# A change to a kernel

A Trainium2 kernel in raw Bass. Each change is traced through the code before it is run; then its result is given, and at the end why.

## The inputs

From the reference program:

~~~python
D_MODEL = 1024
BATCH = 1
SEQ = 512
DEPTH = 2
N_MIXERS = 2
N_LAYERS_A = (DEPTH + 1) // 2
N_LAYERS_B = DEPTH // 2
FOX_HEADS = 16
FOX_HEAD_DIM = D_MODEL // FOX_HEADS
Q_BLOCK = 128
FOX_IN = 4 * D_MODEL + FOX_HEADS
RET_HEADS = 4
RET_QK_DIM = D_MODEL // RET_HEADS
RET_V_DIM = 2 * D_MODEL // RET_HEADS
RET_CHUNK = 128
RET_IN = 2 * RET_HEADS * RET_QK_DIM + 2 * RET_HEADS * RET_V_DIM
N_GROUPS = 4
EXPERTS_PER_GROUP = 8
N_EXPERTS = N_GROUPS * EXPERTS_PER_GROUP
TOP_K = 2
EXPERT_FF = D_MODEL // 2
MOE_BLOCK = 128
EPS = 1e-6
NEG_INF = -1e30
ROPE_BASE = 10000.0
F32 = jnp.float32
GRID_W = 64
CTX_LEN = 256
ROPE_THETA = 10000.0
NORM_EPS = 1e-6
HEAD_DIM = 64
A_HEADS = 8
A_KV_HEADS = 2
A_WINDOW = 128
A_BLOCK = 128
B_HEADS = 8
B_Q_LORA = 384
B_KV_LORA = 256
B_NOPE = 64
B_ROPE = 32
B_V = 64
B_BLOCK = 128
C_HEADS = 16
C_KH = 8
C_KW = 16
A_WIDTH = A_HEADS * HEAD_DIM
A_KV_WIDTH = A_KV_HEADS * HEAD_DIM
B_WIDTH = B_HEADS * B_V
AB_MIX = A_WIDTH + B_WIDTH
def setup_inputs(seed=0):
    out = dict(first_inputs(seed))
    for name, value in second_inputs(seed + 1).items():
        if name != "x":
            out[name + "_2"] = value
    return out
def setup_inputs(seed=0):
    import zlib
    import numpy as np
    out = dict(_drawn_inputs(seed))
    spreads = {}
    factors = {'ret_gn_gain': 5.112,
     'norm_mix': 3.351,
     'router_group_b': 4.847,
     'router_expert_b': 5.041,
     'norm_final': 2.852,
     'ctx_2': 2.843,
     'ada_b_2': 7.329,
     'norm_g_2': 8.0,
     'a_sink_2': 8.0,
     'b_q_norm_g_2': 8.0,
     'b_w_uq_2': 4.763,
     'b_kv_norm_g_2': 8.0,
     'c_rpb_2': 7.887}
    for name, (base, spread) in spreads.items():
        noise = np.random.default_rng([zlib.crc32(name.encode()), seed]).standard_normal(out[name].shape)
        drawn = base * np.exp(spread * noise) if base else spread * noise
        out[name] = __import__('jax').numpy.asarray(drawn.astype(out[name].dtype))
    for name, factor in factors.items():
        out[name] = (out[name] * factor).astype(out[name].dtype)
    return out
~~~

## The kernel

This version passes the check below. Parts that the changes do not touch are left out, as marked.

~~~python
from contextlib import ExitStack
import numpy as np
import concourse.bass as bass
from concourse import mybir
F32 = mybir.dt.float32
U32 = mybir.dt.uint32
ALU = mybir.AluOpType
ACT = mybir.ActivationFunctionType
AXX = mybir.AxisListType.X
P = 128
D = 1024
KC = D // P
SEQ, CTX = 512, 256
NT, NCT = SEQ // P, CTX // P
NTA = NT + NCT
BANK = 512
# ... lines 17 to 21 left out
NE = N_GROUPS * PER_GROUP
NR = N_GROUPS + NE
FF = 512
BR = 64
# ... lines 26 to 30 left out
B_QK = B_NOPE + B_ROPE
# ... lines 32 to 34 left out
LATE = 2
C_ID, C_CAUSAL, C_ANTI, C_ONES, C_BEFORE = 0, 128, 256, 384, 512
C_IOTA, C_BASE, C_WIN = 640, 672, 704
C_COSA, C_SINA, C_COSB, C_SINB = 768, 896, 1024, 1088
# ... lines 39 to 45 stand in the diff
    i, j = np.arange(P)[:, None], np.arange(P)[None, :]
# ... lines 47 to 66 left out
        for at, fn in ((at_cos, np.cos), (at_sin, np.sin)):
            c[:, at:at + NT * 2 * n] = fn(ang).astype(f).reshape(NT, P, 2 * n).transpose(1, 0, 2).reshape(P, -1)
    half = RET_DK // 2
# ... lines 70 to 75 left out
def vectors(inputs):
    def columns(x):
        x = np.asarray(x)
# ... lines 79 to 85 stand in the diff
    v[:, V_END + 48:] = np.asarray(inputs["a_sink_2"])[0]
# ... lines 87 to 90 left out
    at = GRID - 1 - n // 2
    wide[:, :, at:at + n] = rpb
    return np.stack([wide[:, :, GRID - 1 - q:2 * GRID - 1 - q] for q in range(GRID)], 1)
def build(nc, io):
    ctx = ExitStack()
    with ctx:
# ... lines 97 to 99 left out
        def sem(name):
            if name not in sems:
                sems[name] = ctx.enter_context(nc.semaphore(name))
            return sems[name]
        def dram(name, shape):
            return nc.dram_tensor(name, shape, F32, kind="Internal").ap()
        H = sb("H", [P, NT, D])
        HC = sb("HC", [P, NCT, D])
        XT = sb("XT", [P, KC, NTA * P])
        ring = sb("ring", [P, RING, SLOT])
        cst = sb("cst", [P, C_ALL])
        cols = sb("cols", [P, P])
        modc = sb("modc", [P, 2, 24, 2])
        amod = sb("amod", [P, 2, KC, 2])
# ... lines 114 to 119 left out
        s2 = rt[:, 10, 0:64].rearrange("p (a b) -> p a b", a=4)
# ... lines 121 to 129 left out
        arena = sb("arena", [P, arena_f])
# ... lines 131 to 134 left out
        ident = cst[:, C_ID:C_ID + P]
        ones = cst[:, C_ONES:C_ONES + P]
        def bank(i, n=BANK, p=P):
            return psum[0:p, i * BANK:i * BANK + n]
# ... lines 139 to 148 left out
            def __init__(self, name):
                self.sem, self.n = sem(name), 0
# ... lines 151 to 154 left out
            def then(self, eng, ins):
                self.on(ins)
                eng.wait_ge(self.sem, self.n)
        dve_step = Count("dve_step")
# ... lines 159 to 183 left out
        timeline = []
# ... lines 185 to 187 left out
            def __init__(self, tag):
                self.tag, self.earlier = tag, [x for x in stages if self.kind and x.kind == self.kind]
                self.slack = {}
                stages.append(self)
                timeline.append(self)
# ... lines 193 to 195 left out
            def s(self, name):
                return sem(f"{self.kind or self.tag}_{name}")
            def at(self, name):
                return sum(x.totals().get(name, 0) for x in self.earlier)
            def till(self, name, k):
                return self.s(name), self.at(name) + k
# ... lines 202 to 259 left out
            dve.tensor_tensor(y, y, y0, ALU.mult).then_inc(stage.s("rstd"), 1)
# ... lines 261 to 269 left out
            def totals(self):
                return dict(squares=1, inv=1, root=1, rstd=1, rows_a=len(range(0, self.tiles, self.side)),
                            rows_v=self.tiles - len(range(0, self.tiles, self.side)),
                            turned=self.chunks, out_a=len(range(0, self.chunks, self.side)))
# ... lines 274 to 313 left out
        QUARTERS = (0, 0), (0, 1), (1, 0), (1, 1)
        class RawNorm(Stage):
            kind = "norm"
            shift = None
            def __init__(self, tag, gain, shift=None, diag=0):
                super().__init__(tag)
                self.gain, self.shift = gain, shift
# ... lines 321 to 334 stand in the diff
                for g in range(2):
# ... lines 336 to 342 left out
                for g in range(2):
                    pe.wait_ge(self.s("rstd"), self.at("rstd") + g + 1)
                    pe.wait_ge(self.s("rows_a"), self.at("rows_a") + 3 + g)
                    pe.matmul(bank(2 + g, 2 * P), ones, self.DIAG[:, g, :], start=True, stop=True).then_inc(self.s("spread"), 1)
            def take_turned(self, act):
# ... lines 348 to 367 stand in the diff
                    dve.tensor_tensor(self.DIAG[:, g, :].rearrange("p (t n) -> p t n", t=2), ident.unsqueeze(1).broadcast_to([P, 2, P]),
                                      r[:, 2 * g:2 * g + 2].unsqueeze(2).broadcast_to([P, 2, P]), ALU.mult).then_inc(self.s("rstd"), 1)
            def scale_columns(self, dve):
                for n, (g, h) in enumerate(QUARTERS):
# ... lines 372 to 384 stand in the diff
                    i = act.activation(self.junks[0], H[:, t, :], ACT.Square, accum_out=st[:, 0, t:t + 1])
                    if t < even[-1]:
                        act_step.then(act, i)
                i.then_inc(self.s("squares"), 1)
# ... lines 389 to 416 left out
        class Products(Stage):
            kind = "products"
            def totals(self):
# ... lines 420 to 429 stand in the diff
                self.jobs, self.count, self.banks, self.holder, self.width = [], {"v": 0, "a": 0, "p": 0}, 0, {}, width
                self.fills = 0
# ... lines 432 to 454 left out
            def taken(self, eng, j):
                eng.wait_ge(self.s("taken_" + j["eng"]), self.at("taken_" + j["eng"]) + j["k"])
# ... lines 457 to 466 left out
            def all_taken(self, eng):
                for who in "va":
                    eng.wait_ge(self.s("taken_" + who), self.at("taken_" + who) + self.count[who])
            def drains(self, eng, who, first=0, last=None):
                for j in self.jobs[first:last]:
                    if j["eng"] == who:
# ... lines 473 to 483 left out
                        j["take"](eng, [bank(b) for b in j["banks"]]).then_inc(self.s("taken_" + who), 1)
            def pool_sums(self, pool):
                if self.count["p"]:
# ... lines 487 to 492 stand in the diff
            def pool(self, pool):
                self.drains(pool, "p")
        def mm_T(u, at, k, n, cols_, x, tok, ntok, weights=Weights):
# ... lines 496 to 502 left out
        def mm_R(u, at, k, n, c0, width, x, t, weights=Weights):
# ... lines 504 to 517 left out
        def copy_out(side, dst, scale=None):
# ... lines 519 to 529 left out
            def take(eng, ps):
                return eng.activation(dst, ps[0][:, 0:dst.free_size()], func)
# ... lines 532 to 545 left out
        class Sevens:
            P1, U2, U3 = (XT[:, a:a + 2, SEQ:SEQ + 2 * P] for a in (2, 4, 6))
            def __init__(self, S, T1, T2, halves=None, split=()):
                self.S, self.T1, self.T2, self.split = S, T1, T2, split
                self.halves = halves or (XT[:, 0:4], XT[:, 4:8])
# ... lines 551 to 555 left out
            def token_sum(self, n):
                X, (S1, S2, S3, S4) = self.quarter, self.S
# ... lines 558 to 564 stand in the diff
                return Weights.view(u, 0, KC, 512)[:, 4 * h:4 * h + 4, 256 * m:256 * (m + 1)]
# ... lines 566 to 580 left out
            def fill(self, A, B, tokens_first, onto=False):
                def fill(pe, ps):
                    for i in range(2):
                        for c in range(4):
                            x, w = (A[:, c, i * P:(i + 1) * P], B[:, c, :]) if tokens_first else (B[:, c, i * P:(i + 1) * P], A[:, c, :])
                            m = pe.matmul(ps[0][:, 2 * P * i:2 * P * (i + 1)], x, w, start=(not onto and i == 0 and c == 0), stop=(c == 3),
# ... lines 587 to 593 stand in the diff
                was = lambda *names: [last[n] for n in names if n in last]
                def added(dst, src, plus):
                    return lambda dve: dve.tensor_tensor(dst, src, plus, ALU.add) if scale is None else \
                        dve.scalar_tensor_tensor(dst, src, scale, plus, ALU.mult, ALU.add)
# ... lines 598 to 605 stand in the diff
                def taker(s, m, plus):
# ... lines 607 to 614 stand in the diff
                    return take
# ... lines 616 to 619 left out
                        def take(act, ps):
                            for dst, part in out(s, m):
                                i = act.activation(dst, dst, func)
                            return i
# ... lines 624 to 663 left out
        def turned_whole(dst):
            return lambda s, m: [(dst[:, 2 * m:2 * m + 2, 256 * s:256 * (s + 1)], lambda x: x)]
        class OutProj(Stage):
            kind = "outproj"
            def totals(self):
                return dict(diag=len(self.gates()), spread=len(self.gates()), gate=len(self.gates()), filled=2 * self.tiles,
                            added=2 * self.tiles, summed=0 if self.layer is None else 2 * self.tiles)
# ... lines 671 to 684 left out
            def row(self, t):
                return H[:, t, :] if t < NT else HC[:, t - NT, :]
# ... lines 687 to 735 left out
                    pool.tensor_tensor(dst, self.tmp[:, n % 2, :], dst, ALU.add).then_inc(self.s("summed"), 1)
# ... lines 737 to 768 left out
            def totals(self):
                return dict(scored=self.units, max=self.units, exp=self.units, norm=self.units,
                            turned=self.first[-1], pt=self.first[-1], weighed=self.units // 2,
                            out=len(self.pairs), bias0=16 * self.heads * self.table,
                            bias1=16 * self.heads * self.table, banded=self.heads * self.table)
# ... lines 774 to 882 left out
                dve.tensor_scalar(p, p, sm[:, 2, n:n + 1], None, ALU.mult).then_inc(self.s("norm"), 1)
# ... lines 884 to 898 left out
                dve.tensor_scalar(p, p, sm[:, 2, n:n + 1], None, ALU.mult).then_inc(self.s("norm"), 1)
# ... lines 900 to 905 left out
            def diagonals(dve, ps):
                for c in range(KC):
                    i = dve.tensor_scalar(DIAG[:, c, :], ident, modc[:, layer, 16 + c, 0:1], None, ALU.mult)
                return i
# ... lines 910 to 1340 left out
            def __init__(self, tag, on=(1, 6, 7)):
                super().__init__(tag, width=len(on), on=on)
# ... lines 1343 to 1347 left out
            def __init__(self, tag, counts):
                super().__init__(tag)
                self.counts = counts
            def totals(self):
                return self.counts
        class LaneHeads(Stage):
            kind = "attend"
            def totals(self):
                return dict(scored=16, max=16, exp=16, norm=16, turned=16, pt=16, weighed=16, out=8)
# ... lines 1357 to 1396 left out
                dve.tensor_scalar(rows[:, 1, :], HC[:, 1, :], s2[:, 3, 1:2], None, ALU.mult).then_inc(self.norm.s("rows_v"), 1)
# ... lines 1398 to 1416 left out
        class ContextMixing(ContextLane):
# ... lines 1418 to 1432 left out
                def unit(c0, n=256):
                    return CW.add((0, KC, n, w[:, c0:c0 + n]))
# ... lines 1435 to 1529 left out
                    dve.tensor_scalar(self.CQ[t], self.CQ[t], s2[:, 3, 4 + t:5 + t], None, ALU.mult).then_inc(self.lora.s("rows_v"), 1)
# ... lines 1531 to 1534 left out
                        dve.tensor_scalar(dst, src, gain, None, ALU.mult).then_inc(self.lora.s("out_v"), 1)
# ... lines 1536 to 1618 left out
                    dve.tensor_tensor(x, x, inv.unsqueeze(2).broadcast_to([P, NCT, CTX]), ALU.mult).then_inc(self.heads.s("norm"), 1)
# ... lines 1620 to 1694 left out
            def dve(self, dve, e, part):
                if part:
# ... lines 1697 to 1708 left out
                    if e == 27:
                        dve.wait_ge(self.s("kept"), 16 * 4)
# ... lines 1711 to 1716 stand in the diff
                act.dma_start(context_z, self.ZT).then_inc(self.s("kept"), 16)
            def stored(self, act):
                act.wait_ge(self.s("kept"), 16 * 7)
        class ContextValues(ContextLane):
            W0 = ContextLane.W0
            ZT, GATE, DIAG = region(W0, KC, CTX), region(W0 + 2048, D), region(W0 + 3072, KC, P)
            TMP, ROWS, JUNK = region(W0 + 4096, 2, 256), region(W0 + 4608, NCT, D), region(W0 + 6656, D)
# ... lines 1724 to 1738 left out
                        def take(dve, ps, q=q, t=t):
                            at, tmp = slice(256 * q, 256 * (q + 1)), self.TMP[:, t, :]
                            dve_step.then(dve, dve.tensor_tensor(tmp, ps[0][:, 0:256], self.GATE[:, at], ALU.mult))
                            return dve.tensor_tensor(HC[:, t, at], tmp, HC[:, t, at], ALU.add)
# ... lines 1743 to 1784 left out
                    act.dma_start(HC[:, 0, :], io["norm_final"].partition_broadcast(P)).then_inc(sem("second_gain"), 16)
# ... lines 1786 to 1789 left out
            def dve(self, dve, e, part):
                if not part:
                    return
                if e == self.FIRST:
                    for c in range(KC):
                        i = dve.tensor_scalar(self.DIAG[:, c, :], ident, modc[:, 0, 16 + c, 1:2], None, ALU.mult)
                    i.then_inc(self.s("diag"), 1)
# ... lines 1797 to 1801 left out
# ... lines 1802 to 1807 stand in the diff
            def stored(self, act):
                act.wait_ge(self.s("kept"), 32)
        class Experts(Stage):
# ... lines 1811 to 1813 left out
# ... lines 1814 to 1819 stand in the diff
                self.l, self.after, self.route = layer, after, route
# ... lines 1821 to 1837 left out
# ... lines 1838 to 1843 stand in the diff
                return sem(f"{self.tag if name[:2] == 'x_' else self.kind}_{name}")
            def totals(self):
                slots = {f"ready{s}": 16 * sum(1 for v in range(3 * NE) if self.slot(v) == s) for s in range(self.SLOTS)}
                return dict(slots, gated=NE, upped=NE, downed=NE, turned=NE // 2, ht=NE, y=NE, xt=NE // 2, h=NE,
                            h_turned=NE, silu=NE, rows0=16 * (NE // 4 - 1), rows1=16 * NE // 4, stored0=16 * (NE - LATE) // 2, stored1=16 * (NE - LATE) // 2,
# ... lines 1849 to 1906 left out
            def stored(self, e):
                name = f"stored{e % 2}"
                return self.s(name), self.at(name) + 16 * (e // 2 + 1)
# ... lines 1910 to 1938 left out
            def pe(self, pe):
# ... lines 1940 to 1951 left out
                for e in range(NE):
# ... lines 1953 to 1959 left out
                    if e == 0:
# ... lines 1961 to 1978 stand in the diff
                        with pe.If(n > j):
                            pe.wait_ge(self.s("x_rows"), 16 * (j + 1))
                            pe.wait_ge(*self.summed(NT))
# ... lines 1982 to 1998 left out
            def weigh_late(self, pe):
                for t in range(NT):
# ... lines 2001 to 2010 stand in the diff
                                              self.route.LATE_GATE[:, t, e:e + 1], ALU.is_equal, ALU.mult)
                i.then_inc(self.s("late_placed"), 1)
            def lay_late(self, dve):
# ... lines 2014 to 2020 stand in the diff
# ... lines 2021 to 2027 left out
            def summed(self, n):
                return self.s("summed"), self.at("summed") + n
# ... lines 2030 to 2033 left out
            def take_ht(self, dve):
                return dve.tensor_copy(self.HT, bank(4, 4 * BR).rearrange("p (c t) -> p c t", c=4))
# ... lines 2036 to 2042 left out
            def dve(self, dve):
                for e in range(NE):
                    dve.wait_ge(self.s("silu"), self.at("silu") + e + 1)
                    self.hidden(dve).then_inc(self.s("h"), 1)
                    if e % 2 and e < NE - 1:
                        m = e // 2 + 1
# ... lines 2049 to 2056 stand in the diff
                    if e == NE - LATE - 2:
# ... lines 2058 to 2073 left out
            def act(self, act):
                def result(e):
                    act.wait_ge(self.s("downed"), self.at("downed") + e + 1)
                    if e >= 2:
                        act.wait_ge(*self.stored(e - 2))
                    act.activation(self.Y[e % 2], bank(5), ACT.Copy).then_inc(self.s("y"), 1)
# ... lines 2080 to 2091 stand in the diff
                    act.wait_ge(*self.stored(NE - LATE - 2 + half))
                    act.activation(self.Y[half], bank(self.LATE_BANKS[half]), ACT.Copy).then_inc(self.s("y"), 1)
# ... lines 2094 to 2139 left out
        class CombineNorm(RawNorm):
            JUNK = region(3 * NT * D, D)
            def __init__(self, tag, experts):
                super().__init__(tag, gain_cols(V_MIX + KC), diag=2 * NT * D)
                self.experts, self.lane = experts, experts.lane
                self.slack = {(e, other): 1 for e in ("pe", "dve", "act") for other in ("pe", "dve", "act")}
            def totals(self):
                return dict(super().totals(), squares=NT)
# ... lines 2148 to 2157 left out
            def dve(self, dve):
                ms, t_, y, r = (st[:, j, 0:NT] for j in range(4))
                dve.wait_ge(self.s("squares"), self.at("squares") + NT)
                dve_step.then(dve, dve.tensor_scalar(ms, ms, 1.0 / D, EPS, ALU.mult, ALU.add))
                root_of(dve, ms, y, t_, r)
# ... lines 2163 to 2213 stand in the diff
                self.half, self.z, self.c, self.nc_, self.tmp, self.QT, self.KT = half, z, c, nc_, tmp, QT, KT
                self.us, self.lead = (), 0
            def ds(self, name):
                return sem(f"decay_{name}")
            def sp(self, sp):
                for u in self.us:
                    Weights.load(sp, u)
                if not self.half:
# ... lines 2222 to 2230 stand in the diff
                    g = 8 * self.half + h
                    pool.dma_start(self.QT[64:65, h, :], self.c[g:g + 1, :]).then_inc(self.ds("laid"), 16)
                    pool.dma_start(self.KT[65:66, h, :], self.nc_[g:g + 1, :]).then_inc(self.ds("laid"), 16)
                if self.half:
                    route_weights(pool, 0)
                pool.wait_ge(self.ds("laid"), 16 * 16 * (self.half + 1))
# ... lines 2237 to 2270 left out
        class FetchingProducts(Products):
            pairs = ()
            norms = None
            def pool(self, pool):
                if self.norms:
# ... lines 2276 to 2285 stand in the diff
        def gain_cols(at):
            return lambda c: cols[:, at + c:at + c + 1]
# ... lines 2288 to 2308 left out
        def fox():
            QT, KT = region(12288, 8, SEQ), region(16384, 8, SEQ)
            V, GT = region(20480, NT, 512), region(22528, 4, SEQ)
            c, nc_, z, tmp = (region(24576 + 512 * i, SEQ) for i in range(4))
            bf = rt[:, 11, 16:17]
            norm = FirstNorm("n0", gain_cols(V_MIX))
            norm.slack = {(e, other): 1 for e in ("pe", "act", "dve", "pool") for other in done}
            w = io["fox_w_in"][0]
# ... lines 2317 to 2322 stand in the diff
            sevens = Sevens(quads[0:4], quads[4], quads[5])
            for g in range(2):
                p = FoxProducts(f"fox{g}", g, z, c, nc_, tmp, QT, KT)
                us, ms = [], []
# ... lines 2327 to 2383 left out
            def totals(self):
                return dict(scored=NT, decayed=NT, weighed=NT, squares=1, inv=1, root=1, rstd=1, normed=NT, gated=NT, turned=4, laid=2)
            def __init__(self, tag, h, inner, lead, first):
                super().__init__(tag)
                self.h, self.inner, self.lead, self.first = h, inner, lead, first
# ... lines 2389 to 2420 left out
                dve.tensor_copy(st[:, 0, 0:NT], R_MV[:, :, 1]).then_inc(self.s("squares"), 1)
# ... lines 2422 to 2449 left out
        def retention():
# ... lines 2451 to 2472 left out
            for h in range(RET_H):
# ... lines 2474 to 2482 left out
                use_units(p, *(u for u in (*qk, m0, uv, m1, ug, m2) if u is not None))
# ... lines 2484 to 2490 stand in the diff
                    sevens.begin(p).weight_sums(uv)
# ... lines 2492 to 2527 left out
                o = RouteProj("ro3", 1, u, 4, R_YT, **where) if last else OutProj(f"ro{h}", u, 4, R_YT, NT, **where)
# ... lines 2529 to 2535 stand in the diff
            if ctx_too:
                p.job(eng, mm_T(us, at, k, n, cs, x, SEQ, CTX), take_of(dst[:, SEQ:SEQ + CTX]), units=(us,),
                      release=(1,) if release else ())
        ZT_A, ZT_B = region(9216, 4, SEQ), region(24000, 4, SEQ)
        def mixer_a():
            QT, KT = region(12288, 8, SEQ), region(18432, 2, SEQ)
            V, ZT = region(19968, NTA, P), ZT_A
            QR, KR, TMP = region(0, NT, 512), region(2048, NT, P), region(2560, 4, 256)
# ... lines 2544 to 2550 left out
            uz = Weights.add((0, KC, 512, w[:, 768:1280]))
# ... lines 2552 to 2558 stand in the diff
                    pend.pop(0)()
            def turn_pairs(dve, s, m, sums, plus):
# ... lines 2561 to 2571 left out
                dve.tensor_tensor(dst[:, :, :, :, 0], tmp[0], tmp[1], ALU.subtract)
# ... lines 2573 to 2578 stand in the diff
                def later(t=t):
                    def take(eng, ps):
# ... lines 2581 to 2589 left out
            for t in range(NT):
# ... lines 2591 to 2599 left out
                def later(t=t, kr=kr, made=made):
                    def take(act, ps):
                        for g in range(2):
                            i = act.activation(KT[0:DH, g, t * P:(t + 1) * P], ps[0][g * DH:(g + 1) * DH, 0:P], ACT.Copy)
                        return i
# ... lines 2605 to 2613 stand in the diff
            def scores(h, i):
# ... lines 2615 to 2624 left out
            def __init__(self, tag, p, sides):
                super().__init__(tag)
                self.p, self.sides = p, sides
                self.items = [(k, t) for k in range(2) for t in range(NT)]
# ... lines 2629 to 2760 left out
                            def take(eng, ps):
                                src = ps[0][0:B_QK, :].rearrange("p (h t) -> p h t", h=4)
                                return eng.activation(dst[0:B_QK, :, t * P:(t + 1) * P], src, ACT.Copy, scale=sc or 1.0)
# ... lines 2764 to 2901 left out
~~~

## The check

Each version is built for the chip and then run in the instruction-level simulator with its race detector on. The run must end, and the outputs must be finite and agree with the reference within bounds. A version can fail by a data race, a semaphore race, a deadlock, NaN or inf, wrong values, a read of memory that it has not written, or a refusal by the build. The simulator fills memory that was never written with NaN and refuses most reads of bytes that still belong to an earlier tile.

## Change 1, to the kernel above

~~~diff
--- before.py
+++ after.py
@@ -39,7 +39,7 @@
 C_SLOT, C_TOKEN, C_VALUE, C_NONE = 1152, 1216, 1224, 1232
 C_ALL = 1240
 V_MIX, V_FFN, V_NG, V_C, V_CC, V_GN, V_BQ, V_BKV, V_FP = 0, 16, 32, 48, 56, 64, 80, 83, 88
-V_END = 104
+V_NF, V_END, V_GA = 104, 112, 112
 def constants():
     f = np.float32
     c = np.zeros((P, C_ALL), f)
@@ -79,7 +79,7 @@
         return x.reshape(-1, P).T
     v = np.zeros((P, V_END + 56), np.float32)
     for at, name in ((V_MIX, "norm_mix"), (V_FFN, "norm_ffn"), (V_NG, "norm_g_2"), (V_C, "c_2"), (V_CC, "c_ctx_2"),
-                     (V_GN, "ret_gn_gain"), (V_BQ, "b_q_norm_g_2"), (V_BKV, "b_kv_norm_g_2"), (V_END, "ada_b_2")):
+                     (V_GN, "ret_gn_gain"), (V_BQ, "b_q_norm_g_2"), (V_BKV, "b_kv_norm_g_2"), (V_NF, "norm_final"), (V_END, "ada_b_2")):
         x = columns(inputs[name])
         v[:, at:at + x.shape[1]] = x
     v[:, V_FP:V_FP + 2 * KC] = np.asarray(inputs["norm_ffn"]).reshape(2, P, KC).transpose(1, 0, 2).reshape(P, -1)
@@ -321,14 +321,14 @@
                 self.DIAG = region(diag, 2, 2 * P)
                 self.junks = region(diag + 1024, D), region(diag + 2048, D)
             def totals(self):
-                return dict(squares=1, turned=8, rows_a=8, rstd=2, spread=2, out_v=4, out_a=4 if self.shift else 0)
+                return dict(squares=1, turned=8, rows_a=8, rstd=2, spread=2, out_v=5 if self.shift else 4, out_a=3 if self.shift else 0)
             def row(self, t):
                 return H[:, t, :]
             def rows_there(self, pe, g):
                 pass
             def quarters(self):
-                name = "out_a" if self.shift else "out_v"
-                return [(self.s(name), self.at(name) + n + 1) for n in range(4)]
+                names = [("out_a", n + 1) for n in range(3)] + [("out_v", 5)] if self.shift else [("out_v", n + 1) for n in range(4)]
+                return [(self.s(name), self.at(name) + n) for name, n in names]
             def x(self, h, g):
                 return XT[:, 4 * h:4 * h + 4, 2 * P * g:2 * P * (g + 1)]
             def pe(self, pe):
@@ -348,20 +348,16 @@
                 for n in range(8):
                     g, j = divmod(n, 4)
                     act.wait_ge(self.s("turned"), self.at("turned") + n + 1)
-                    if self.shift:
-                        i = act.activation(XT[:, 2 * j:2 * j + 2, 2 * P * g:2 * P * (g + 1)],
-                                           bank(n).rearrange("p (c n) -> p c n", c=2), ACT.Copy)
-                    else:
-                        for c in (2 * j, 2 * j + 1):
-                            i = act.activation(XT[:, c, 2 * P * g:2 * P * (g + 1)], bank(n)[:, c % 2 * 2 * P:(c % 2 + 1) * 2 * P],
-                                               ACT.Copy, scale=self.gain(c))
+                    for c in (2 * j, 2 * j + 1):
+                        i = act.activation(XT[:, c, 2 * P * g:2 * P * (g + 1)], bank(n)[:, c % 2 * 2 * P:(c % 2 + 1) * 2 * P],
+                                           ACT.Copy, scale=self.gain(c))
                     i.then_inc(self.s("rows_a"), 1)
             def add_shift(self, act):
-                for n, (g, h) in enumerate(QUARTERS):
+                for n, (g, h) in enumerate(QUARTERS[:3]):
                     act.wait_ge(self.s("out_v"), self.at("out_v") + n + 1)
                     for c in range(4 * h, 4 * h + 4):
                         x = XT[:, c, 2 * P * g:2 * P * (g + 1)]
-                        i = act.activation(x, x, ACT.Identity, bias=self.shift(c))
+                        i = act.activation(x, x, ACT.Identity, bias=self.shift(c, c + 1))
                     i.then_inc(self.s("out_a"), 1)
             def diagonals(self, dve, r):
                 for g in range(2):
@@ -372,13 +368,12 @@
                     dve.wait_ge(self.s("spread"), self.at("spread") + g + 1)
                     dve.wait_ge(self.s("rows_a"), self.at("rows_a") + 4 * g + 2 * h + 2)
                     R = bank(2 + g, 2 * P)
-                    if self.shift:
-                        for c in range(4 * h, 4 * h + 4):
-                            x = XT[:, c, 2 * P * g:2 * P * (g + 1)]
-                            i = dve.scalar_tensor_tensor(x, x, self.gain(c), R, ALU.mult, ALU.mult)
-                    else:
-                        i = dve.tensor_tensor(self.x(h, g), self.x(h, g), R.unsqueeze(1).broadcast_to([P, 4, 2 * P]), ALU.mult)
-                    i.then_inc(self.s("out_v"), 1)
+                    dve.tensor_tensor(self.x(h, g), self.x(h, g), R.unsqueeze(1).broadcast_to([P, 4, 2 * P]), ALU.mult)\
+                        .then_inc(self.s("out_v"), 1)
+                if self.shift:
+                    dve.wait_ge(self.s("out_v"), self.at("out_v") + 4)
+                    dve.tensor_tensor(self.x(1, 1), self.x(1, 1), self.shift(4, 8).unsqueeze(2).broadcast_to([P, 4, 2 * P]), ALU.add)\
+                        .then_inc(self.s("out_v"), 1)
             def act(self, act):
                 even = range(0, NT, 2)
                 for t in even:
@@ -420,10 +415,11 @@
                 return dict(filled=self.fills, taken_v=self.count["v"], taken_a=self.count["a"], taken_p=self.count["p"], small=self.small)
             small = 0
             weights = Weights
-            gate = None
-            def behind(self, norm):
+            gate = lane = None
+            def behind(self, norm, lane=None):
+                self.lane = lane
                 self.gate = norm.quarters()
-                self.slack |= {(e, other): 1 for e in ("pe", "pool") for other in ("pe", "dve", "act")}
+                self.slack |= {(e, other): 1 for e in ("pe", "dve") for other in ("pe", "dve", "act")}
             def __init__(self, tag, width=8, on=None):
                 super().__init__(tag)
                 self.on = range(width) if on is None else on
@@ -487,6 +483,8 @@
                     self.drains(pool, "p")
                     pool.wait_ge(self.s("taken_p"), self.at("taken_p") + self.count["p"])
             def dve(self, dve):
+                if self.lane:
+                    self.lane.stored(dve)
                 self.drains(dve, "v")
             def act(self, act):
                 self.drains(act, "a")
@@ -558,7 +556,12 @@
                 dst, a, b, op = ((S1, X(0, 1), X(1, 1), ALU.add), (S2, S1, X(0, 0), ALU.subtract),
                                  (S3, X(0, 0), X(0, 1), ALU.subtract), (S4, X(1, 0), S2, ALU.subtract))[n - 1]
                 needs = {2: (1,), 4: (2,)}.get(n, ())
-                self.sums[n] = self.p.side("v", lambda dve, ps: dve.tensor_tensor(dst, a, b, op), needs=[self.sums[k] for k in needs])
+                gate = self.p.gate if n == 1 else None
+                def take(dve, ps):
+                    for g in gate[2:] if gate else ():
+                        dve.wait_ge(*g)
+                    return dve.tensor_tensor(dst, a, b, op)
+                self.sums[n] = self.p.side("v", take, needs=[self.sums[k] for k in needs])
             def wq(self, u, h, m):
                 if u in self.split:
                     return Weights.view(u, 2048 * m, KC, 256)[:, 4 * h:4 * h + 4, :]
@@ -587,7 +590,7 @@
                                           skip_group_check=True)
                     return m
                 return fill
-            def unit(self, u, tokens_first, out=None, scale=None, func=None, then=None, lead=False, hook=None, post=None, early=None, when=None):
+            def unit(self, u, tokens_first, out=None, scale=None, func=None, then=None, lead=False, hook=None, post=None, early=None):
                 p, X, S, w = self.p, self.quarter, self.S, lambda h, m: self.wq(u, h, m)
                 last = self.last
                 view = lambda ps: ps[0].rearrange("p (i n) -> p i n", i=2)
@@ -598,8 +601,6 @@
                 def copy_p1(act, ps):
                     return act.activation(self.P1, view(ps), ACT.Copy, scale=1.0 if scale is None else scale)
                 def take11(act, ps):
-                    if when:
-                        when(act)
                     for dst, part in out(0, 0):
                         i = act.activation(dst, part(view(ps)), func or ACT.Copy, scale=1.0 if scale is None else scale)
                     return i
@@ -607,8 +608,6 @@
                     if hook:
                         return lambda dve, ps: hook(dve, s, m, view(ps), plus)
                     def take(dve, ps):
-                        if when:
-                            when(dve)
                         for dst, part in out(s, m):
                             i = added(dst, part(view(ps)), part(plus))(dve)
                         return i
@@ -1711,6 +1710,8 @@
                         self.second[1].drains(dve, "v")
                 for step in self.steps(e, part):
                     self.attend_dve(dve, *step)
+            def taken_by(self, pe):
+                pe.wait_ge(*self.heads.till("out", self.HEADS // 2))
             def finished(self, act):
                 act.wait_ge(self.s("kept"), 16 * 6)
                 act.wait_ge(*self.heads.till("out", self.HEADS // 2))
@@ -1802,6 +1803,10 @@
                 if e == 14:
                     self.norm_out_dve(dve)
                 self.last.drains(dve, "v", *in_share(e, 15, 27, 16))
+                if e == 27:
+                    CombineNorms.gains(dve)
+            def taken_by(self, pe):
+                self.last.all_taken(pe)
             def finished(self, act):
                 self.last.all_taken(act)
                 act.dma_start(context_v_c, self.VC).then_inc(self.s("kept"), 16)
@@ -1814,6 +1819,7 @@
             YG = region(ARENA0 + SLOT, NT, 2, D)
             SUMS = (0, 2, 6, 4)
             LATE_BANKS = (5, 2)
+            BY_PE = 2
             def __init__(self, tag, layer, after, route, lane):
                 super().__init__(tag)
                 self.lane = lane
@@ -1838,6 +1844,7 @@
                 self.yb = y_dram.rearrange("(b p) (h n) -> b h p n", p=BR, h=2)
                 self.YX = x[:, 3072:3072 + BANK]
                 self.ST = self.XG[0][:, 0:NT * 3 * BR].rearrange("p (t r) -> p t r", t=NT)
+                self.OWN = self.XG[0][:, D - 2 * P:D - P], self.XG[0][:, D - P:D]
                 self.S = [self.XG[1][:, n * NT * P:(n + 1) * NT * P] for n in (1, 0)]
                 self.y_halves = y_dram.rearrange("r (h n) -> (r h) n", h=2)
             def s(self, name):
@@ -1961,18 +1968,19 @@
                         self.route.count(pe)
                     if e % 2 and e < NE - 1:
                         turn(e // 2 + 1)
-                    if e and not (self.l and e == NE - LATE):
+                    if e and e != NE - LATE:
                         down(e - 1)
                     self.lane.pe(pe, e, 0)
                     pe.wait_ge(self.s("h"), self.at("h") + e + 1)
                     self.turn_h(pe).then_inc(self.s("h_turned"), 1)
                     self.lane.pe(pe, e, 1)
-                    if self.l and e == NE - LATE - 1:
+                    if e == NE - LATE - 1:
                         down(e)
                     if e == NE - LATE:
                         self.turn_late(pe)
                 n = pe.value_load(ovn[0:1, 0:1], min_val=0, max_val=EXTRA)
                 down(NE - 1)
+                self.weigh_early(pe)
                 self.weigh_late(pe)
                 with pe.If(n > 0):
                     for j in range(EXTRA):
@@ -2001,10 +2009,21 @@
                     for half in range(2):
                         if t == 0:
                             pe.wait_ge(self.s("y"), self.at("y") + NE - LATE + half + 1)
-                        i = pe.matmul(bank(self.SUMS[t] + half), self.S[half][:, t * P:(t + 1) * P], self.Y[half], start=True, stop=True)
+                        i = pe.matmul(bank(self.SUMS[t] + half), self.S[half][:, t * P:(t + 1) * P], self.Y[half], start=(t != self.BY_PE),
+                                      stop=True, skip_group_check=True)
                     i.then_inc(self.s("late_weighed"), 1)
+            def weigh_early(self, pe):
+                t = self.BY_PE
+                self.lane.taken_by(pe)
+                pe.wait_ge(self.s(f"got{t}"), self.at(f"got{t}") + 16)
+                for half in range(2):
+                    for k in range(2):
+                        pe.matmul(bank(self.SUMS[t] + half), self.OWN[k], self.YG[:, t, k, half * BANK:(half + 1) * BANK],
+                                  start=(k == 0), stop=(k == 1))
             def place_late(self, dve):
                 dve.wait_ge(self.s("turned"), self.at("turned") + NE // 2 - 1)
+                for k in range(2):
+                    dve.tensor_scalar(self.OWN[k], ident, self.route.EARLY_GATES[:, k, self.BY_PE:self.BY_PE + 1], None, ALU.mult)
                 for t in range(NT):
                     for n, e in enumerate((0, 1, 0)):
                         i = dve.tensor_scalar(self.ST[:, t, n * BR:(n + 1) * BR], cst[:, C_SLOT:C_SLOT + BR], self.route.LATE_AT[:, t, e:e + 1],
@@ -2014,7 +2033,7 @@
                 dve.wait_ge(self.s("late_turned"), self.at("late_turned") + 1)
                 dve.tensor_copy(self.XG[1], psum[:, 2 * BANK:4 * BANK]).then_inc(self.s("late_laid"), 1)
             def collect_early(self, dve):
-                for t in range(NT):
+                for t in (x for x in range(NT) if x != self.BY_PE):
                     dve.wait_ge(self.s(f"got{t}"), self.at(f"got{t}") + 16)
                     for k in range(2):
                         i = dve.scalar_tensor_tensor(H[:, t, :], self.YG[:, t, k, :], self.route.EARLY_GATES[:, k, t:t + 1], H[:, t, :],
@@ -2049,8 +2068,9 @@
                         dve.wait_ge(self.s("turned"), self.at("turned") + m + 1)
                         self.take_x(dve, m, P).then_inc(self.s("xt"), 1)
                     self.lane.dve(dve, e, 0)
-                    dve.wait_ge(self.s("h_turned"), self.at("h_turned") + e + 1)
-                    self.take_ht(dve).then_inc(self.s("ht"), 1)
+                    if e < NE - 1:
+                        dve.wait_ge(self.s("h_turned"), self.at("h_turned") + e + 1)
+                        self.take_ht(dve).then_inc(self.s("ht"), 1)
                     if e == 0:
                         self.route.overflow(dve)
                     self.lane.dve(dve, e, 1)
@@ -2080,12 +2100,14 @@
                 for e in range(NE):
                     act.wait_ge(self.s("upped"), self.at("upped") + e + 1)
                     self.silu(act).then_inc(self.s("silu"), 1)
-                    if 0 < e < NE - LATE + (not self.l):
+                    if 0 < e < NE - LATE:
                         result(e - 1)
                     self.lane.act(act, e, 0)
                     self.lane.act(act, e, 1)
-                    if self.l and e == NE - LATE - 1:
+                    if e == NE - LATE - 1:
                         result(e)
+                act.wait_ge(self.s("h_turned"), self.at("h_turned") + NE)
+                act.activation(self.HT, bank(4, 4 * BR).rearrange("p (c t) -> p c t", c=4), ACT.Copy).then_inc(self.s("ht"), 1)
                 n = act.value_load(ovn[0:1, 0:1], min_val=0, max_val=EXTRA)
                 act.wait_ge(self.s("downed"), self.at("downed") + NE)
                 for half in range(2):
@@ -2163,51 +2185,50 @@
                 self.diagonals(dve, r)
                 self.scale_columns(dve)
         class CombineNorms(RawNorm):
-            Z = region(2 * NT * D, NT, D)
-            G, JUNK = HC[:, 0, :], region(13312, D)
+            JUNKS = region(2 * NT * D, NT, D)
+            G, GG = HC[:, 0, :], HC[:, 1, :]
             one, two = slice(0, NT), slice(NT, 2 * NT)
             def __init__(self, tag, experts):
-                super().__init__(tag, lambda c: amod[:, 0, c, 0:1], lambda c: modc[:, 0, c, 0:1], diag=NT * D)
+                super().__init__(tag, gain_cols(V_GA), lambda c, d: modc[:, 0, c:d, 0], diag=NT * D)
                 self.experts, self.lane = experts, experts.lane
                 self.slack = {(e, other): 1 for e in ("pe", "dve", "act") for other in ("pe", "dve", "act")}
             def totals(self):
-                return dict(super().totals(), squares=2 * NT, rows_v=NT)
-            def row(self, t):
-                return self.Z[:, t, :]
+                return dict(super().totals(), squares=NT)
             def rows_there(self, pe, g):
-                pe.wait_ge(self.s("rows_v"), self.at("rows_v") + 2 * g + 2)
+                pe.wait_ge(*self.experts.summed(2 * g + 2))
             def act(self, act):
-                for k in range(2):
-                    for t in range(NT):
-                        n = NT * k + t
-                        act.wait_ge(*((self.s("rows_v"), self.at("rows_v") + t + 1) if k else self.experts.summed(t + 1)))
-                        if n:
-                            act.wait_ge(self.s("squares"), self.at("squares") + n)
-                        act.activation(self.JUNK, (self.Z if k else H)[:, t, :], ACT.Square, accum_out=s2[:, 0, n:n + 1])\
-                            .then_inc(self.s("squares"), 1)
+                for t in range(NT):
+                    act.wait_ge(*self.experts.summed(t + 1))
+                    act.activation(self.JUNKS[:, t, :], H[:, t, :], ACT.Square, accum_out=s2[:, 0, t:t + 1]).then_inc(self.s("squares"), 1)
                 self.take_turned(act)
                 self.add_shift(act)
                 self.lane.stored(act)
+            @classmethod
+            def gains(cls, dve):
+                dve.wait_ge(sem("second_gain"), 16)
+                dve.tensor_tensor(cls.GG, cls.G, cls.G, ALU.mult)
+                dve_step.then(dve, dve.tensor_tensor(cols[:, V_GA:V_GA + KC], cols[:, V_NF:V_NF + KC], amod[:, 0, :, 0], ALU.mult))
             def dve(self, dve):
-                dve.wait_ge(sem("second_gain"), 16)
                 for t in range(NT):
-                    dve.wait_ge(*self.experts.summed(t + 1))
-                    dve.tensor_tensor(self.Z[:, t, :], H[:, t, :], self.G, ALU.mult).then_inc(self.s("rows_v"), 1)
-                dve.wait_ge(self.s("squares"), self.at("squares") + 2 * NT)
-                ms, both = s2[:, 0, self.one], s2[:, 0, self.two]
+                    dve.wait_ge(self.s("squares"), self.at("squares") + t + 1)
+                    x = self.JUNKS[:, t, :]
+                    i = dve.tensor_tensor_reduce(x, x, self.GG, 1.0, 0.0, ALU.mult, ALU.add, s2[:, 0, NT + t:NT + t + 1])
+                dve_step.then(dve, i)
+                ms, both, all_ = s2[:, 0, self.one], s2[:, 0, self.two], slice(0, 2 * NT)
                 dve_step.then(dve, dve.tensor_scalar(ms, ms, 1.0 / D, EPS, ALU.mult, ALU.add))
                 dve_step.then(dve, dve.tensor_scalar(s2[:, 1, self.two], ms, EPS, None, ALU.mult))
                 dve_step.then(dve, dve.scalar_tensor_tensor(both, both, 1.0 / D, s2[:, 1, self.two], ALU.mult, ALU.add))
-                root_of(dve, both, s2[:, 2, self.two], s2[:, 1, self.two], s2[:, 3, self.one])
-                self.diagonals(dve, s2[:, 3, self.one])
-                root_of(dve, ms, s2[:, 2, self.one], s2[:, 3, self.two], s2[:, 1, self.one])
+                root_of(dve, s2[:, 0, all_], s2[:, 2, all_], s2[:, 1, all_], s2[:, 3, all_])
+                self.diagonals(dve, s2[:, 3, self.two])
                 dve.nop().then_inc(sem("first_root"), 1)
                 self.scale_columns(dve)
             def scale_rows(self, pool):
                 pool.wait_ge(sem("first_root"), 1)
                 for t in range(NT):
-                    pool.tensor_scalar(H[:, t, :], self.Z[:, t, :], s2[:, 1, t:t + 1], None, ALU.mult).then_inc(sem("first_root"), 1)
-                pool.wait_ge(sem("first_root"), NT + 1)
+                    pool.tensor_scalar(H[:, t, :], H[:, t, :], s2[:, 3, t:t + 1], None, ALU.mult).then_inc(sem("first_root"), 1)
+                    pool.wait_ge(sem("first_root"), 2 * t + 2)
+                    pool.tensor_tensor(H[:, t, :], H[:, t, :], self.G, ALU.mult).then_inc(sem("first_root"), 1)
+                pool.wait_ge(sem("first_root"), 2 * NT + 1)
         class FoxProducts(Products):
             def __init__(self, tag, half, z, c, nc_, tmp, QT, KT):
                 super().__init__(tag)
@@ -2222,9 +2243,6 @@
                     clear_blocks(sp)
             def pool(self, pool):
                 self.pool_sums(pool)
-                pool.memset(self.QT[64:66, :, :], 1.0).then_inc(self.ds("ones"), 1)
-                pool.memset(self.KT[64:66, :, :], 1.0).then_inc(self.ds("ones"), 1)
-                pool.wait_ge(self.ds("ones"), 2 * self.half + 2)
                 if not self.half:
                     pool.wait_ge(self.ds("cum"), 1)
                 for h in range(8):
@@ -2276,10 +2294,11 @@
                     self.norms.lane.stored(pool)
                 self.pool_sums(pool)
                 pool.wait_ge(done["act"], place(self.tag))
-                if self.norms:
-                    self.norms.scale_rows(pool)
                 for dst, src in self.pairs:
                     pool.dma_start(dst, src).then_inc(self.s("fetched"), 16)
+                if self.norms:
+                    self.taken(pool, self.sums_made)
+                    self.norms.scale_rows(pool)
                 pool.wait_ge(*self.till("fetched", 16 * len(self.pairs)))
             def totals(self):
                 return dict(super().totals(), fetched=16 * len(self.pairs))
@@ -2317,6 +2336,9 @@
             def small(pool):
                 pool.dma_start(wr[:, :, 0:FOX_H], w[:, 4 * D:4 * D + FOX_H].rearrange("(c p) g -> p c g", p=P)).then_inc(sem("forget_w"), 16)
                 pool.dma_start(bf[0:FOX_H], io["fox_b_f"][0].unsqueeze(1)).then_inc(sem("forget_w"), 16)
+                for x in (QT, KT):
+                    pool.memset(x[64:66, :, :], 1.0).then_inc(sem("decay_ones"), 1)
+                pool.wait_ge(sem("decay_ones"), 2)
                 pool.wait_ge(sem("forget_w"), 32)
             norm.pool = small
             quads = [region(1024 * a, 4, 256) for a in range(6)]
@@ -2484,7 +2506,8 @@
                 if h == 0:
                     loads(p, (R_ROT, io["rot"]), (R_DEC, io["decay"]))
                     sevens.split += (qk[0],)
-                    p.behind(next(x for x in timeline if x.tag == "cb0"))
+                    cb0 = next(x for x in timeline if x.tag == "cb0")
+                    p.behind(cb0, cb0.lane)
                     sevens.begin(p).weight_sums(qk[0], tokens=True, eng="v")
                     queries_keys(p, qk[0], (p.s("small"), p.at("small") + 32), lambda: sevens.weight_sums(uv), True)
                 else:
@@ -2529,7 +2552,7 @@
                 o.slack = {("pe", "dve"): 1}
                 use_units(o, u)
         def mod_norms(layer):
-            RawNorm(f"m{layer}", lambda c: amod[:, layer, c, 0:1], lambda c: modc[:, layer, c, 0:1], diag=18432)
+            RawNorm(f"m{layer}", lambda c: amod[:, layer, c, 0:1], lambda c, d: modc[:, layer, c:d, 0], diag=18432)
         def tok_T(p, us, at, k, n, cs, x, dst, take_of, eng, ctx_too=True, release=False):
             p.job(eng, mm_T(us, at, k, n, cs, x, 0, SEQ), take_of(dst[:, 0:SEQ]), units=(us,),
                   release=(1,) if release and not ctx_too else ())
@@ -2552,7 +2575,7 @@
             use_units(p, uq, uk, uz)
             p.slack = {(e, "pool"): 1 for e in ("pe", "act", "dve")}
             p.norms = next(x for x in timeline if x.tag == "cb1")
-            p.behind(p.norms)
+            p.behind(p.norms, p.norms.lane)
             pend = []
             def flush(n):
                 while len(pend) > n:
@@ -2573,6 +2596,7 @@
                 return dve.tensor_tensor(dst[:, :, :, :, 1], tmp[2], tmp[3], ALU.add)
             quarters = {}
             sevens.begin(p).weight_sums(uq, tokens=True, eng="v")
+            p.sums_made = sevens.sums[4]
             sevens.unit(uq, True, hook=turn_pairs, post=lambda s, m, job: quarters.update({(s, m): job}),
                         then=lambda: sevens.weight_sums(uz), lead=True)
             for t in range(NT):
@@ -2605,9 +2629,7 @@
                     return p.job("a", turn([kr]), take, after=[made])
                 pend.append(later)
                 flush(NT)
-            def rows_scaled(eng):
-                eng.wait_ge(*p.till("fetched", 16 * len(p.pairs)))
-            sevens.unit(uz, False, turned_whole(ZT), func=ACT.Silu, when=rows_scaled)
+            sevens.unit(uz, False, turned_whole(ZT), func=ACT.Silu)
             flush(0)
             near = lambda i: [k for k in (i + 1, i - 1) if 0 <= k < NT]
             edge = lambda i: 384 - len(near(i)) * P
~~~

### Trace

1. Hunks in order.
 - Constants: `V_NF, V_END, V_GA = 104, 112, 112`; `vectors` packs `norm_final` at column 104.
 - `RawNorm`: counts of `out_v`/`out_a`; ACT always applies the gain; the fourth quarter's shift goes to DVE.
 - `Products`: `behind` takes a lane, slack moves from pool to dve, and `dve` calls `lane.stored`.
 - `Sevens`: `token_sum` 1 waits on the gate; `when` is dropped.
 - Lanes: `taken_by`; `CombineNorms.gains` at e == 27.
 - `Experts`: `OWN` in `XG[0]`, token tile 2 weighed by PE in banks 6 and 7, layer 0 follows layer 1's schedule, and the last `HT` copy moves to ACT.
 - `CombineNorms`: `JUNKS`, `GG`, one root over eight columns, pool scaling of H in place.
 - Fox: the memsets move to `small`.
 - `FetchingProducts`: DMAs before scaling. Mixers: `sums_made`, no `rows_scaled`.

2. Columns. `norm_final` fills 8 columns, 104 to 111. `ada_b_2` starts at 112 and takes 48; `a_sink_2` starts at 160; the width is 168. `cols` is 128 wide, so `V_GA` 112 to 119 fits. The load of `cols` and any early use of those columns are left out. `gains` writes them at e = 27 of the second Experts stage, long after the modulation values are formed.

3. Are the `RawNorm` counts consistent? With a shift, DVE issues four multiplies (`out_v` 1 to 4), waits for 4, then adds the shift on `x(1, 1)` (5). ACT adds on `QUARTERS[:3]`, giving `out_a` 1 to 3. Totals are 5 and 3. `quarters` returns out_a 1, 2, 3 and out_v 5 in the order (0,0),(0,1),(1,0),(1,1). The two shift writers touch different quarters, and each waits for its product. `self.shift(4, 8)` is [P, 4], made [P, 4, 256]; ACT's bias `self.shift(c, c + 1)` is [P, 1]. Banks: the spread into bank 2 + g waits `rows_a` 3 + g, so that bank is already copied out. Without a shift the counts stay 4 and 0.

4. Token-sum gate. Sum 1 waits `gate[2:]`. For cb1 that is out_a 3 and out_v 5; out_a 3 covers quarters 0 to 2. For cb0 it is out_v 3 and 4. All of XT is then ready. Could DVE's new slack let an earlier weight sum overwrite a region still being read? DVE has itself waited on `squares` and `spread`, so ACT's junk and PE's DIAG reads are over; `self.lane.stored(dve)` covers the lane's stores, and pool is not in the new slack. Closed for the printed users.

5. `OWN`. `ST` spans 4·3·64 = 768 columns; `OWN` takes 768 to 1023 of `XG[0]`. No overlap. `place_late` waits `turned` 15, after pair 14, the last even pair. `OWN` is written on DVE before the final ST write that increments `late_placed`; `turn_late` on PE consumes ST before `weigh_early`, though its wait line is left out.

6. PSUM for tile 2. `SUMS[2]` = 6, so halves go to banks 6 and 7. `weigh_early` starts with k = 0, adds k = 1; `weigh_late` uses `start=False` for t = 2 and adds on. The Trainium skill's PSUM page says a matmul without the first flag adds where the bit is set, and these columns were just written. The other late tiles start in banks 0 to 5, so they do not clear those bits. `taken_by` waits for the lane's drains. YG tile 2 is guarded by `got2`. Could a zero in the diagonal meet a NaN? YG rows were already multiplied by their own gates in the passing code, so they have to be finite there.
 DVE now skips tile 2 in `collect_early`. What follows that loop is left out; a per-tile increment there cannot be checked. The late sum brings in bank 6/7, which now holds the early part as well.

7. Layer 0 schedule. At e = 29 PE does down(28), turns h(29), then down(29); ACT does result(28), its lane parts, result(29). At e = 30 PE skips down; at 31 it does down(30). The loop ends with down(31). Each expert goes down once, y counts match, and y 30 no longer waits for the e = 30 trip. No cycle is formed: down(29) needs ht 30 from DVE, which needs h_turned 30, already issued.

8. `HT` on ACT. DVE increments `ht` 31 times, ACT once. Can a different increment meet a wait? PE's down(30) waits for ht 31 before it issues the turn that makes h_turned 32, and ACT waits for that, so the two engines' increments are ordered. The skill says MATMULs complete in program order, so down(30)'s read of HT ends first. Bank 4 is next rewritten by tile 3's late weighing, after ACT's later `y`. Closed.

9. `CombineNorms` algebra. With v1 = mean(h²)+EPS, the two norms together scale by 1/sqrt(mean(h²g²) + EPS·v1). The code puts EPS·ms in `s2[:, 1, two]` and adds both/D. Correct. One root over columns 0 to 7 leaves the first factors in `s2[:, 3, 0:4]` and the combined ones in 4 to 7. `diagonals` uses `two`; pool uses column t, the first factor. The gain on XT is norm_final times amod, as needed.

10. Buffers there. Might `JUNKS` (8192 to 12287) hit YG data still read? ACT writes tile t only after `summed(t + 1)`. Both the PE early reads and the DVE early collection precede the late sums in their engines' orders, so the earlier reads are covered. DVE waits `squares` t + 1 before its in-place reduce; `accum_out` of ACT is columns 0 to 3, of DVE 4 to 7. `tensor_tensor_reduce` has fp32 SBUF operands; its signature is not printed.
 `GG` is `HC[:, 1, :]`. The context norm's DVE read of that row increments `rows_v`, which PE waits for before the `turned` that DVE waits for in `norm_out_dve`, so DVE knows it complete. `gains` waits `second_gain` 16; the DMA is issued by the lane's ACT in left-out trips. `dve_step.then` completes the write of V_GA, and `summed` → PE → `turned` carries it to ACT. GG is read on DVE after that same wait.

11. Pool scaling. `first_root`: the nop gives 1; t = 0 gives 2, wait 2, gives 3; t = 1 gives 4, wait 4; the end is 9, and the final wait is 9. The nop is a sequencer instruction, which the skill says does not prove completion. `diagonals` consumes r before it, and in the passing code `root_of` was followed at once by that nop; its inner waits are partly left out, with `y` finished by `then_inc(... "rstd")` in a sibling. In addition pool now waits `self.taken(pool, self.sums_made)`, which lies behind all of `scale_columns` and the spread. So s2 has landed, and every PE and ACT read of H is over. The suspicion ends there.
 ZT writes at 9216 no longer need `rows_scaled`: pool does not read that region, and DVE's read of `JUNKS` ends before the gate opens.

12. Fox ones. `small` sets rows 64 and 65 of QT and KT and waits `decay_ones` 2; later DMAs overwrite only QT row 64 and KT row 65. Half 1 needs QT row 65 and KT row 64 to survive. The products fill head dims 0 to 63. No printed writer touches those rows between halves, though the attention stage and the initial arena users are left out.

13. Weighing. No printed line yields a certain failure. The riskiest new access is pool's in-place scaling of H, closed by `self.taken(pool, self.sums_made)`. What remains is the unseen tail of `collect_early`, the unseen users of the arena around the moved memsets and the unseen signature of the reduce. The forecast is a pass.

Verdict before the run: it passes the check (chance of passing: 72 in 100).

### Result

The version passed the check.

## Why change 1 passed

A near version failed with a data race:

~~~text
RaceCondition: Single-core race (core 0)
WRITE(arena) without proper synchronization with prior op READ(arena) that updates early_kept to 112, but this WRITE only waited on early_kept >= 96. The prior op is SDMA packets on HWDGE queue of Activation (qActDynamicHW) engines 0,1,2,3,4,5,6,7,8,9,10,11,12,13,14,15 (#11 on engine 0).
Prior Instruction I-14521 : ACT DMACopy wait:S[attend_out]>=16 out=[dt.float32@context_z_set:[[2048, 128], [1, 2048]]] in=[dt.float32@arena_set+18432:[[26624, 128], [1, 2048]]] queue=qActDynamicHW mode=Copy oob_is_err=True cce_op=AluOpType.bypass single_packet=False ant_dge_precooked=True  update:S[early_kept]+=16
[cut]
~~~

From that version to this one:

~~~diff
--- before.py
+++ after.py
@@ -416,6 +416,7 @@
             small = 0
             weights = Weights
-            gate = None
-            def behind(self, norm):
+            gate = lane = None
+            def behind(self, norm, lane=None):
+                self.lane = lane
                 self.gate = norm.quarters()
                 self.slack |= {(e, other): 1 for e in ("pe", "dve") for other in ("pe", "dve", "act")}
@@ -483,4 +484,6 @@
                     pool.wait_ge(self.s("taken_p"), self.at("taken_p") + self.count["p"])
             def dve(self, dve):
+                if self.lane:
+                    self.lane.stored(dve)
                 self.drains(dve, "v")
             def act(self, act):
@@ -554,8 +557,8 @@
                                  (S3, X(0, 0), X(0, 1), ALU.subtract), (S4, X(1, 0), S2, ALU.subtract))[n - 1]
                 needs = {2: (1,), 4: (2,)}.get(n, ())
-                gate = self.p.gate if n in (1, 3) else None
+                gate = self.p.gate if n == 1 else None
                 def take(dve, ps):
-                    if gate:
-                        dve.wait_ge(*gate[(3, 2)[n // 2]])
+                    for g in gate[2:] if gate else ():
+                        dve.wait_ge(*g)
                     return dve.tensor_tensor(dst, a, b, op)
                 self.sums[n] = self.p.side("v", take, needs=[self.sums[k] for k in needs])
@@ -2504,5 +2507,6 @@
                     loads(p, (R_ROT, io["rot"]), (R_DEC, io["decay"]))
                     sevens.split += (qk[0],)
-                    p.behind(next(x for x in timeline if x.tag == "cb0"))
+                    cb0 = next(x for x in timeline if x.tag == "cb0")
+                    p.behind(cb0, cb0.lane)
                     sevens.begin(p).weight_sums(qk[0], tokens=True, eng="v")
                     queries_keys(p, qk[0], (p.s("small"), p.at("small") + 32), lambda: sevens.weight_sums(uv), True)
@@ -2572,5 +2576,5 @@
             p.slack = {(e, "pool"): 1 for e in ("pe", "act", "dve")}
             p.norms = next(x for x in timeline if x.tag == "cb1")
-            p.behind(p.norms)
+            p.behind(p.norms, p.norms.lane)
             pend = []
             def flush(n):
~~~

The place most likely to break was DVE's new freedom in `behind`: `(e, other): 1 for e in ("pe", "dve")` lets DVE start the next products stage without waiting for the whole norm stage to end on ACT. In the kernel before the change that slack covered `pe` and `pool` only, so DVE likely stayed behind ACT's last act there, `self.lane.stored(act)` (printed for `CombineNorms`; `CombineNorm.act` is left out); the code that turns slack into waits is left out too.

The lane's ACT ends with `act.dma_start(context_z, self.ZT).then_inc(self.s("kept"), 16)`, the seventh increment. On `kept`, `finished` waits only for `16 * 6` = 96 before issuing it; `stored` waits `16 * 7` = 112. The near version's message names this DMA reading `arena`, updating `early_kept` to 112, and a write that had waited only for 96. The writer is cut off; since the repair's new wait on that count is DVE's, it is likely a DVE sum or drain of the products behind `cb0`.

This version passes `cb0.lane` to `behind`, and `Products.dve` runs `self.lane.stored(dve)` before any drain, so DVE waits for 112. The repair also moves the quarter gate of token sum 3 to token sum 1, which then waits for both, but those gates count `out_v` and `out_a` and say nothing of that store. The deciding rule, from the message, is that a write that nothing else orders after the DMA reading those bytes must wait for that DMA's full count; the Trainium skill's DMA page likewise lets only the full increment prove completion.

The trace in hindsight. The forecast was right. Step 4 decided it: it asked whether DVE's new slack could overwrite a region still being read and closed that with `self.lane.stored(dve)`, the line the near version lacked, though without the counts 96 and 112. Step 13 misjudged the risk: it named pool's scaling of H as the riskiest new access, while the near version broke on a write into `arena` that DVE's new slack let run early. 

Steps 2, 5, 6, 8, 10 and 12 leaned on left-out lines: the load of `cols`, ST's reader, the tail of `collect_early`, the wait in `down`, the signature of `tensor_tensor_reduce`, and other arena users. The pass settles for the simulator that the reduce builds, that the skipped tile leaves no wait unmet, and that rows 64 and 65 keep usable values. It settles nothing about a chip.

To carry over. When a change lets an engine run ahead of an earlier stage, list the DMAs still reading the memory that engine writes next, and check that, where nothing else orders its write after such a DMA, it waits for that DMA's full semaphore count, not the count reached before the last DMA was issued.
